# A change to a kernel

A Trainium2 kernel in Tile for eight cores. Each change is traced through the code before it is run; then its result is given, and at the end why.

## The inputs

From the reference program:

~~~python
D_MODEL = 1024
BATCH = 1
SEQ = 2048
DEPTH = 1
FOURIER_WIDTH = D_MODEL // 2
FOURIER_GROUPS = 4
FOURIER_GROUP_CH = FOURIER_WIDTH // FOURIER_GROUPS
SSM_WIDTH = D_MODEL // 2
SSM_GROUP_CH = 16
SSM_GROUPS = SSM_WIDTH // SSM_GROUP_CH
SSM_STATE = 64
DT_MIN = 1e-3
DT_MAX = 1e-1
N_BRANCHES = 2
IN_WIDTH = FOURIER_WIDTH + SSM_WIDTH + N_BRANCHES * D_MODEL
MOE_GROUPS = 8
EXPERTS_PER_GROUP = 8
N_EXPERTS = MOE_GROUPS * EXPERTS_PER_GROUP
MOE_TOP_K = 2
D_EXPERT = D_MODEL // 2
MOE_BLOCK = 128
RMS_EPS = 1e-6
kernel_name = "hybrid_fnet_s5_hiermoe_encoder_block"
_drawn_inputs = setup_float32
def setup_float32(seed: int = 0) -> dict:
    key = jax.random.key(0)
    ks = jax.random.split(key, 24)
    f32 = jnp.float32
    def nrm(k, shape, scale):
        return jax.random.normal(k, shape, f32) * scale
    S, F, D = SSM_WIDTH, FOURIER_WIDTH, D_MODEL
    G, N, C = SSM_GROUPS, SSM_STATE, SSM_GROUP_CH
    n_idx = jnp.arange(N, dtype=f32)
    return {
        'x': nrm(ks[0], (BATCH, SEQ, D), 1.0),
        'mix_norm_g': 1.0 + nrm(ks[1], (DEPTH, D), 0.02),
        'w_in': nrm(ks[2], (DEPTH, D, IN_WIDTH), D ** -0.5),
        'w_fourier_out': nrm(ks[3], (DEPTH, F, D), F ** -0.5),
        'ssm_A_re': -0.5 + nrm(ks[4], (DEPTH, 2, G, N), 0.01),
        'ssm_A_im': math.pi * n_idx + nrm(ks[5], (DEPTH, 2, G, N), 0.01),
        'ssm_log_dt': jax.random.uniform(ks[6], (DEPTH, 2, G), f32, math.log(DT_MIN), math.log(DT_MAX)),
        'ssm_B_re': nrm(ks[7], (DEPTH, 2, G, N, C), (2 * C) ** -0.5),
        'ssm_B_im': nrm(ks[8], (DEPTH, 2, G, N, C), (2 * C) ** -0.5),
        'ssm_C_re': nrm(ks[9], (DEPTH, 2, G, C, N), N ** -0.5),
        'ssm_C_im': nrm(ks[10], (DEPTH, 2, G, C, N), N ** -0.5),
        'ssm_D': nrm(ks[11], (DEPTH, S), 1.0),
        'ssm_w_glu': nrm(ks[12], (DEPTH, S, S), S ** -0.5),
        'w_ssm_out': nrm(ks[13], (DEPTH, S, D), S ** -0.5),
        'w_out': nrm(ks[14], (DEPTH, D, D), D ** -0.5),
        'ffn_norm_g': 1.0 + nrm(ks[15], (DEPTH, D), 0.02),
        'router_group_w': nrm(ks[16], (DEPTH, D, MOE_GROUPS), D ** -0.5),
        'router_group_b': nrm(ks[17], (DEPTH, MOE_GROUPS), 0.01),
        'router_expert_w': nrm(ks[18], (DEPTH, D, N_EXPERTS), D ** -0.5),
        'router_expert_b': nrm(ks[19], (DEPTH, N_EXPERTS), 0.01),
        'expert_w_gate': nrm(ks[20], (DEPTH, N_EXPERTS, D, D_EXPERT), D ** -0.5),
        'expert_w_up': nrm(ks[21], (DEPTH, N_EXPERTS, D, D_EXPERT), D ** -0.5),
        'expert_w_down': nrm(ks[22], (DEPTH, N_EXPERTS, D_EXPERT, D), D_EXPERT ** -0.5),
        'final_norm_g': 1.0 + nrm(ks[23], (D,), 0.02),
    }
def setup_float32(seed=0):
    import zlib
    import numpy as np
    out = dict(_drawn_inputs(seed))
    spreads = {}
    factors = {'mix_norm_g': 3.353,
     'ssm_A_re': 64.0,
     'router_group_b': 37.183,
     'router_expert_b': 21.602,
     'final_norm_g': 8.453,
     'ssm_B_re': 2.814,
     'ssm_B_im': 2.72,
     'ssm_C_re': 2.7,
     'ssm_C_im': 2.8,
     'ffn_norm_g': 4.885}
    for name, (base, spread) in spreads.items():
        noise = np.random.default_rng([zlib.crc32(name.encode()), seed]).standard_normal(out[name].shape)
        drawn = base * np.exp(spread * noise) if base else spread * noise
        out[name] = __import__('jax').numpy.asarray(drawn.astype(out[name].dtype))
    for name, factor in factors.items():
        out[name] = (out[name] * factor).astype(out[name].dtype)
    return out
def setup_inputs():
    return {k: jnp.asarray(v).astype(jnp.bfloat16) for k, v in setup_float32(0).items()}
~~~

## The kernel

This version passes the check below. Parts that the changes do not touch are left out, as marked.

~~~python
import math
from contextlib import ExitStack
import numpy as np
import concourse.bass as bass
import concourse.tile as tile
from concourse import mybir
from concourse.kernels.custom_comms.operand import get_peer_info
from concourse.libnrt import PhysicalAddress, logical_to_physical_core_id
_GROUPS = [list(range(8))]
F32 = mybir.dt.float32
BF = mybir.dt.bfloat16
F16 = mybir.dt.float16
U32 = mybir.dt.uint32
I32 = mybir.dt.int32
ACT = mybir.ActivationFunctionType
ALU = mybir.AluOpType
AX = mybir.AxisListType
CORES = ("core_a", "core_b", "hbm")
def input_shard_spec():
    return {
        "expert_w_gate": (None, CORES, None, None),
        "expert_w_up": (None, CORES, None, None),
# ... lines 23 to 33 left out
    def __init__(self):
        self.parts, self.at, self.w = [], {}, 0
    def add(self, name, a):
        a = np.broadcast_to(np.asarray(a, np.float64), (128, np.asarray(a).shape[-1]))
        self.at[name] = (self.w, a.shape[1])
        self.parts.append(a)
        self.w += a.shape[1]
    def array(self):
        return np.ascontiguousarray(np.concatenate(self.parts, 1).astype(np.float32))
# ... lines 43 to 87 left out
    be = 2 * np.pi * ((tau * k2) % 16) / 16
# ... lines 89 to 113 left out
def kernel(tc, ins, outs):
    nc = tc.nc
    V, S, G, T, SY = nc.vector, nc.scalar, nc.gpsimd, nc.tensor, nc.sync
# ... lines 117 to 122 left out
    with ExitStack() as es:
        def pool(name, bufs=1, **kw):
            return es.enter_context(tc.tile_pool(name=name, bufs=bufs, **kw))
# ... lines 126 to 131 left out
        def ps(shape, dt=F32, tag="mm", bufs=4, name="ps"):
            return psum.tile(shape, dt, tag=tag, bufs=bufs, name=name)
        def tpb(shape, dt=BF):
            return psum.tile(shape, dt, tag="tp", bufs=2, name="tp")
        def pre(shape, dt=F32):
            return psum.tile(shape, dt, tag="pre", bufs=2, name="pre")
        pf_s = es.enter_context(ExitStack())
        pf = pf_s.enter_context(tc.tile_pool(name="pf", bufs=1))
        pa = es.enter_context(ExitStack())
        pha = pa.enter_context(tc.tile_pool(name="pha", bufs=1, side="right"))
        pin_s = pa.enter_context(ExitStack())
        pin = pin_s.enter_context(tc.tile_pool(name="pin", bufs=1, side="right"))
        tat = con.tile([128, ta.w], F32, name="tat")
        tbt = pf.tile([128, tb.w], F32, name="tbt")
        tct = pf.tile([128, tcn.w], F32, name="tct")
        def A(n):
            o, w = ta.at[n]
            return tat[:, o:o + w]
        def B(n):
            o, w = tb.at[n]
            return tbt[:, o:o + w]
        def C(n):
            o, w = tcn.at[n]
            return tct[:, o:o + w]
        w_in = ins["w_in"]
        x = ins["x"]
        xo = own.tile([128, 2, 1024], BF, name="xo")
# ... lines 159 to 161 left out
        def in_load(i, k, eng):
            if k == 0:
                wu_.append(ring.tile([128, 8, 512], BF, tag="w", name="wui"))
            eng.dma_start(out=wu_[-1][:, k:k + 4], in_=w_in[0, k * 128:k * 128 + 512, i * 512:i * 512 + 512].rearrange("(k p) c -> p k c", p=128))
        in_load(1, 0, SY)
        SY.dma_start(out=xo[:], in_=x[0, bass.ds(pid * 256, 256), :].rearrange("(h p) d -> p h d", p=128))
        vec = pin.tile([16, 128], BF, name="vec")
        S.dma_start(out=vec[0:8, :], in_=ins["mix_norm_g"][0, :].rearrange("(k p) -> k p", p=128))
        S.dma_start(out=vec[8:16, :], in_=ins["ffn_norm_g"][0, :].rearrange("(k p) -> k p", p=128))
        araw = pin.tile([8, 2, 2, 64], BF, name="araw")
        craw = pin.tile([128, 2, 2, 64], BF, name="craw")
        braw = pin.tile([128, 2, 8, 16], BF, name="braw")
        ldt = pin.tile([128, 8], BF, name="ldt")
        draw = pin.tile([4, 8, 16], BF, name="draw")
# ... lines 176 to 190 left out
        rnk = con.tile([128, 1], F32, name="rnk")
        V.tensor_copy(out=rnk[:], in_=C("rank"))
        xall = nc.dram_tensor("xall", [2048, 1024], BF)
        zacc = nc.dram_tensor("zacc", [2176, 1024], BF)
        fence = nc.dram_tensor("fence", [32, 16], BF)
        oall = [nc.dram_tensor(f"oall{h}", [1024, 1024], BF) for h in range(2)]
        zero = con.tile([128, 512], BF, name="zero")
        V.memset(zero[:], 0.0)
        def warm(n):
            wp = ps([128, 512])
            for _ in range(n):
                T.matmul(wp[:], zero[:, 0:128], zero[:], start=True, stop=True)
        warm(16)
        ident = A("ident")
        identb = con.tile([128, 128], BF, name="identb")
        V.tensor_copy(out=identb[:], in_=ident)
        onesf = con.tile([128, 128], F32, name="onesf")
        G.memset(onesf[:], 1.0)
        mhalf = con.tile([128, 16], F32, name="mhalf")
        G.memset(mhalf[:], -0.5)
        def rstd(out, in_, n, width):
            G.tensor_scalar(out=out, in0=in_, scalar1=1.0 / n, scalar2=1e-6, op0=ALU.mult, op1=ALU.add)
            G.tensor_tensor(out=out, in0=out, in1=mhalf[:, 0:width], op=ALU.pow)
        MAGIC = 12582912.0
        def frac8(out, tmp):
            V.tensor_scalar(out=tmp, in0=out, scalar1=MAGIC, scalar2=None, op0=ALU.add)
            V.tensor_scalar(out=tmp, in0=tmp, scalar1=MAGIC, scalar2=None, op0=ALU.subtract)
            V.tensor_tensor(out=out, in0=out, in1=tmp, op=ALU.subtract)
        def frac(out, in_, tmp):
            V.tensor_scalar(out=tmp, in0=in_, scalar1=MAGIC, scalar2=MAGIC, op0=ALU.add, op1=ALU.subtract)
            V.tensor_tensor(out=out, in0=in_, in1=tmp, op=ALU.subtract)
        def sin(out, in_, scale=6.2831845):
            S.activation(out=out, in_=in_, func=ACT.Sin, scale=scale)
        def cos(out, in_):
            V.scalar_tensor_tensor(out=in_, in0=in_, scalar=-1.0, in1=in_, op0=ALU.mult, op1=ALU.max)
            S.activation(out=out, in_=in_, func=ACT.Sin, scale=-6.2831845, bias=A("hpi"))
        early = es.enter_context(ExitStack())
        early.enter_context(tc.manual_schedule(engines={mybir.EngineType.PE, mybir.EngineType.DVE, mybir.EngineType.Activation}))
        first = own.tile([128, 1], F32, name="first")
        S.activation(out=first[:], in_=onesf[:, 0:1], func=ACT.Square)
        gps = pre([128, 16], BF)
        T.transpose(gps[:], vec[:], identb[0:16, 0:16])
        gT = con.tile([128, 16], F32, name="gT")
        V.tensor_copy(out=gT[:], in_=gps[:])
        hg = gat.tile([128, 8, 2, 256], BF, tag="hg", name="hg")
        sso = own.tile([128, 2], F32, name="sso")
        invo = own.tile([128, 2], F32, name="invo")
# ... lines 238 to 247 left out
        for h in range(2):
            junk = pin.tile([128, 1024], BF, tag="junk", bufs=1, name="junk")
# ... lines 250 to 252 left out
        us = pin.tile([128, 8, 2, 64], F32, tag="io", bufs=3, name="us")
        fs = pin.tile([128, 8, 2, 64], F32, tag="io", bufs=3, name="fs")
        uf = pin.tile([128, 4, 256], F32, tag="io", bufs=3, name="uf")
        usd = nc.dram_tensor("usd", [2048, 64], F32)
        ufd = nc.dram_tensor("ufd", [2048, 64], F32)
        US = pha.tile([128, 4, 16, 16], F32, name="US")
        UF = pf.tile([128, 8, 16, 8], F32, name="UF")
        def columns(dst, raw, dram, src, cw):
            view = dram[:, :].rearrange("(r h p) c -> p r h c", h=2, p=128)
            with tc.collective(replica_groups=_GROUPS, shared_outs=[dram[:, :]], sems=1) as cc:
                inc = cc.remote_dma_broadcast_einops(view, src[:], remote_sem=cc.sems[0], rearrange="R P S H C -> S P R H C")
                cc.wait_inc(cc.sems[0], inc, acquire=[dram[:, :]])
# ... lines 265 to 270 left out
        usr = pin.tile([128, 16, 64], F32, tag="io", bufs=3, name="usr")
        ufr = pin.tile([128, 16, 64], F32, tag="io", bufs=3, name="ufr")
# ... lines 273 to 287 left out
        invb = own.tile([128, 256], F32, name="invb")
        ibp = ps([128, 256])
        for h in range(2):
            dgt = own.tile([128, 128], F32, tag="dgt", bufs=2, name="dgt")
            V.tensor_scalar(out=dgt[:], in0=ident, scalar1=invo[:, h:h + 1], scalar2=None, op0=ALU.mult)
            T.matmul(ibp[:, h * 128:h * 128 + 128], onesf[:], dgt[:], start=True, stop=True)
        V.tensor_copy(out=invb[:], in_=ibp[:])
# ... lines 295 to 299 left out
        at = pin.tile([128, 2, 8], F32, name="at")
        V.tensor_copy(out=at[:], in_=aps[:].rearrange("p (r e) -> p r e", r=2))
        ar, ai = at[:, 0, :], at[:, 1, :]
        dt = pin.tile([128, 8], F32, name="dt")
        S.activation(out=dt[:], in_=ldt[:], func=ACT.Exp)
        lr = pin.tile([128, 8], F32, name="lr")
        lrc = pin.tile([128, 8], F32, name="lrc")
        r1 = pin.tile([128, 8], F32, name="r1")
        t8 = pin.tile([128, 8], F32, name="t8")
        V.tensor_tensor(out=lr[:], in0=ar, in1=dt[:], op=ALU.mult)
        V.tensor_scalar(out=lrc[:], in0=lr[:], scalar1=-18.0, scalar2=None, op0=ALU.max)
        V.scalar_tensor_tensor(out=r1[:], in0=ai, scalar=1.0 / (2 * math.pi), in1=dt[:], op0=ALU.mult, op1=ALU.mult)
        frac8(r1[:], t8[:])
        rad = pha.tile([128, 8], F32, name="rad")
        S.activation(out=rad[:], in_=lr[:], func=ACT.Exp, scale=16.0)
        one = pin.tile([128, 8, 8], F32, name="one")
        k1 = lambda i: one[:, i, :]
        S.activation(out=k1(0), in_=lr[:], func=ACT.Exp)
        ex = pin.tile([128, 2, 4, 48], F32, name="ex")
        qa = pin.tile([128, 2, 4, 48], F32, name="qa")
        qb = pin.tile([128, 2, 4, 48], F32, name="qb")
        qt = pin.tile([128, 2, 4, 48], F32, name="qt")
        qt2 = pin.tile([128, 2, 4, 48], F32, name="qt2")
# ... lines 323 to 325 left out
        V.tensor_tensor(out=ex[:, :, :, 0:32], in0=dg3(lr[:], 32), in1=kv("kk", 0, 32), op=ALU.mult)
        V.tensor_tensor(out=ex[:, :, :, 32:48], in0=dg3(lrc[:], 16), in1=kv("kk", 32, 48), op=ALU.mult)
        S.activation(out=fl(ex[:]), in_=fl(ex[:]), func=ACT.Exp)
        V.tensor_tensor(out=qt[:], in0=dg3(r1[:], 48), in1=kv("kk", 0, 48), op=ALU.mult)
# ... lines 330 to 335 left out
        V.tensor_copy(out=k1(3), in_=r1[:])
# ... lines 337 to 340 left out
        ct = pin.tile([128, 2, 8, 16], F32, name="ct")
        V.tensor_copy(out=ct[:].rearrange("p r e c -> p (r e c)"), in_=cps[:])
        dps = pre([128, 4], BF)
        T.transpose(dps[:], draw[:].rearrange("p s c -> p (s c)"), identb[0:4, 0:4])
        dcol = pin.tile([128, 4], F32, name="dcol")
        V.tensor_copy(out=dcol[:], in_=dps[:])
# ... lines 347 to 349 left out
        V.tensor_scalar(out=k1(1), in0=k1(1), scalar1=-1.0, scalar2=None, op0=ALU.add)
# ... lines 351 to 353 left out
        V.reciprocal(out=k1(3), in_=k1(3))
# ... lines 355 to 362 left out
        bt = pin.tile([128, 2, 8, 16], F32, name="bt")
        bm = pin.tile([128, 2, 8, 16], F32, name="bm")
# ... lines 365 to 372 left out
        gates = gat.tile([128, 16, 256], F32, tag="gates", name="gates")
        wgt = []
        def gate_load(q):
            wt = ring.tile([128, 8, 512], BF, tag="w", name="wgt")
            SY.dma_start(out=wt[:], in_=w_in[0, :, 1024 + q * 512:1536 + q * 512].rearrange("(k p) c -> p k c", p=128))
            wgt.append(wt)
        def gate_block(q, *halves):
            wt = wgt[q]
            for mp in halves:
# ... lines 382 to 387 left out
                gt_ = gat.tile([128, 2, 256], F32, tag="gt_", bufs=1, name="gt_")
# ... lines 389 to 401 left out
        glw = ring.tile([128, 8, 512], BF, tag="w", name="glw")
        for hl in range(2):
            SY.dma_start(out=glw[64 * hl:64 * hl + 64], in_=ins["ssm_w_glu"][0].rearrange("(k p) c -> p k c", p=64))
        sow = ring.tile([128, 4, 1024], BF, tag="w", name="sow")
# ... lines 406 to 408 left out
        V.tensor_copy(out=US[:].rearrange("p g t c -> p t g c"), in_=usr[:].rearrange("p t (g c) -> p t g c", c=16))
        S.copy(out=UF[:].rearrange("p b t c -> p t b c"), in_=ufr[:].rearrange("p t (b c) -> p t b c", c=8))
        UT = pha.tile([128, 4, 2, 128], F32, name="UT")
# ... lines 412 to 418 left out
        r16 = pin.tile([128, 8], F32, name="r16")
        V.tensor_scalar(out=r16[:], in0=r1[:], scalar1=16.0, scalar2=None, op0=ALU.mult)
        frac8(r16[:], t8[:])
        rot = pin.tile([128, 8, 128], F32, tag="s4k", bufs=4, name="rot")
        rt2 = pin.tile([128, 8, 128], F32, tag="s4k", bufs=4, name="rt2")
        cosT = pha.tile([128, 8, 128], F32, name="cosT")
        sinT = pha.tile([128, 8, 128], F32, name="sinT")
        cixb = A("cidx").rearrange("p (d c) -> p d c", d=2).unsqueeze(2).to_broadcast([128, 2, 4, 128])
        fl3 = lambda a: a.rearrange("p e c -> p (e c)")
        V.tensor_tensor(out=rot[:].rearrange("p (d g) c -> p d g c", d=2), in0=cixb, in1=dg3(r16[:], 128), op=ALU.mult)
        frac(fl3(rot[:]), fl3(rot[:]), fl3(rt2[:]))
        sin(fl3(sinT[:]), fl3(rot[:]), A("sgs"))
        cos(fl3(cosT[:]), fl3(rot[:]))
        def outer(eng, out, d, lo, hi, v, tmp, last=None):
            sh = [128, 4, hi - lo, 16]
            b1 = lambda q: q[:, d, :, lo:hi].unsqueeze(3).to_broadcast(sh)
            b2 = lambda i: v[:, i, 4 * d:4 * d + 4].unsqueeze(2).to_broadcast(sh)
            eng.tensor_tensor(out=out, in0=b1(qa), in1=b2(0), op=ALU.mult)
            eng.tensor_tensor(out=tmp, in0=b1(qb), in1=b2(1), op=ALU.mult)
            (last or eng).tensor_tensor(out=out, in0=out, in1=tmp, op=ALU.add)
        wlT = pha.tile([128, 8, 2, 128], F32, name="wlT")
        m1 = pha.tile([128, 8, 16, 16], F32, name="m1")
        tg = pha.tile([128, 4, 2, 2, 128], F32, name="tg")
        wl = pin.tile([128, 2, 4, 16, 16], F32, name="wl")
        wn = pin.tile([128, 2, 4, 8, 16], F32, name="wn")
        mc = pin.tile([128, 2, 4, 8, 16], F32, name="mc")
        f2 = lambda a: a.rearrange("p s c -> p (s c)")
        for d in range(2):
            otg = pin.tile([128, 4, 8, 16], F32, tag="otg", bufs=1, name="otg")
            outer(G, mc[:, d], d, 40, 48, ct, otg[:])
            otv = pin.tile([128, 4, 16, 16], F32, tag="s4k", bufs=4, name="otv")
            outer(V, m1[:, 4 * d:4 * d + 4], d, 16, 32, ct, otv[:], G if d else None)
            otv = pin.tile([128, 4, 16, 16], F32, tag="s4k", bufs=4, name="otv")
            outer(V, wl[:, d], d, 0, 16, bt, otv[:])
            otg = pin.tile([128, 4, 8, 16], F32, tag="otg", bufs=1, name="otg")
# ... lines 454 to 461 left out
        for g in range(4):
# ... lines 463 to 467 left out
            ta_ = pin.tile([128, 128], F32, tag="tga", bufs=1, name="tga")
            tb_ = pin.tile([128, 128], F32, tag="tgb", bufs=1, name="tgb")
# ... lines 470 to 477 left out
        pru = pa.enter_context(tc.tile_pool(name="pru", bufs=1, side="right"))
        pf2 = pf_s.enter_context(tc.tile_pool(name="pf2", bufs=1))
        vf = pru.tile([128, 4, 129], F32, name="vf")
        vb = pru.tile([128, 4, 129], F32, name="vb")
        V.memset(vf[:, :, 0:1], 0.0)
        V.memset(vb[:, :, 128:129], 0.0)
        sh_ = pru.tile([128, 8, 128], F32, tag="sh_", name="sh_")
        eh = pru.tile([128, 8, 128], F32, tag="eh", name="eh")
        def crossed(out, in_, sl):
            for lo, hi in ((0, 64), (64, 0)):
                V.tensor_tensor(out=out[lo:lo + 64], in0=in_[hi:hi + 64], in1=sinT[hi:hi + 64, sl], op=ALU.mult)
        for hf in range(2):
# ... lines 490 to 494 left out
            tm = pru.tile([128, 4, 128], F32, tag="stm", bufs=2, name="stm")
# ... lines 496 to 498 left out
        for hf in range(2):
# ... lines 500 to 507 left out
            tm = pru.tile([128, 4, 128], F32, tag="stm", bufs=2, name="stm")
# ... lines 509 to 514 left out
        YH = pru.tile([128, 16, 2, 64], BF, tag="YH", name="YH")
        yps = [(ps, pre)[g // 2]([128, 256]) for g in range(4)]
# ... lines 517 to 523 left out
        for g in range(4):
            yg = pru.tile([128, 16, 16], F32, tag="yg", bufs=2, name="yg")
# ... lines 526 to 528 left out
        FH = pf2.tile([128, 16, 2, 64], BF, tag="FH", name="FH")
        zt = [pf2.tile([128, 4, 2, 128], F32, tag=f"zt{i}", name="zt") for i in range(2)]
        for bp in range(4):
# ... lines 532 to 535 left out
            z0 = pf2.tile([128, 2, 256], F32, tag="z0", bufs=2, name="z0")
            z1 = pf2.tile([128, 2, 256], F32, tag="z1", bufs=2, name="z1")
# ... lines 538 to 545 left out
        YT = pf2.tile([128, 8, 256], BF, name="YT")
# ... lines 547 to 553 left out
        YR = own.tile([128, 8, 256], BF, tag="YR", name="YR")
# ... lines 555 to 558 left out
        ring2 = es.enter_context(tc.tile_pool(name="ring2", bufs=9, side="right"))
# ... lines 560 to 562 left out
        for n in range(2):
            t = ring2.tile([128, 8, 512], BF, tag="w", name="wow")
# ... lines 565 to 567 left out
        def load(n):
            for i in range(len(wts), len(wts) + n):
                e, q = divmod(i, 3)
                nm, cols = (("gate", 512), ("up", 512), ("down", 1024))[q]
                t = (ring if 7 <= i % 13 < 11 else ring2).tile([128, 4096 // cols, cols], BF, tag="w", name="w" + nm)
                SY.dma_start(out=t[:], in_=ins["expert_w_" + nm][0, e].rearrange("(k p) c -> p k c", p=128))
                wts.append(t)
        load(2)
        wit = con.tile([128, 8], U32, name="wit")
        S.dma_start(out=wit[:], in_=d_wi[:, :])
        wfo = []
        def fourier_rows(i):
            t = ring.tile([128, 4, 1024], BF, tag="w", name="wfo")
            for r in range(4):
                G.indirect_dma_start(out=t[:, r, :], out_offset=None, in_=ins["w_fourier_out"][0],
                                     in_offset=bass.IndirectOffsetOnAxis(ap=wit[:, 4 * i + r:4 * i + r + 1], axis=0))
            wfo.append(t)
# ... lines 585 to 587 left out
        y32 = pf2.tile([128, 4, 256], F32, tag="y32", name="y32")
        ycp = pf2.tile([128, 4, 256], BF, tag="ycp", name="ycp")
# ... lines 590 to 602 left out
        fq = pf2.tile([128, 4, 128], F32, tag="zt0", name="fq")
        S.copy(out=fq[:, 1:4], in_=fps[1][:, 1:4])
        for f in range(2):
            fr = pf2.tile([128, 4, 128], F32, tag="z1", bufs=2, name="fr")
# ... lines 607 to 613 left out
        def glu(mp):
            gp = ps([128, 2, 256])
            for i in range(2):
                m = mp * 2 + i
                for r in range(8):
                    T.matmul(gp[:, i], glw[:, r, m * 128:m * 128 + 128], YR[:, r], start=(r == 0), stop=(r == 7))
            sg = pf2.tile([128, 2, 256], F32, tag="z0", bufs=2, name="sg")
            S.activation(out=sg[:], in_=gp[:], func=ACT.Sigmoid)
            return sg
        sgs = [glu(0)]
        FT = pf2.tile([128, 8, 256], BF, name="FT")
# ... lines 625 to 629 left out
        FR = own.tile([128, 8, 256], BF, name="FR")
# ... lines 631 to 638 left out
        ygl = pf2.tile([128, 4, 2, 256], BF, tag="FH", name="ygl")
# ... lines 640 to 645 left out
        yps = [ps([128, 2, 256]) for _ in range(4)]
        def ys_rows(m, ks):
            for k in ks:
                for hl in range(2):
                    T.matmul(yps[m // 2][:, m % 2], sow[:, k, m * 128:m * 128 + 128], ygl[:, k, hl], start=(k == 0 and hl == 0), stop=(k == 3 and hl == 1))
# ... lines 651 to 658 left out
        mid = pool("mid")
        pb = es.enter_context(ExitStack())
        phb = pb.enter_context(tc.tile_pool(name="phb", bufs=1))
        rwb = mid.tile([128, 8, 72], BF, name="rwb")
        S.dma_start(out=rwb[:, :, 0:8], in_=ins["router_group_w"][0].rearrange("(k p) c -> p k c", p=128))
        S.dma_start(out=rwb[:, :, 8:72], in_=ins["router_expert_w"][0].rearrange("(k p) c -> p k c", p=128))
        rb = mid.tile([128, 72], BF, name="rb")
        S.dma_start(out=rb[:, 0:8], in_=ins["router_group_b"][:, :].to_broadcast([128, 8]))
        S.dma_start(out=rb[:, 8:72], in_=ins["router_expert_b"][:, :].to_broadcast([128, 64]))
        g3b = mid.tile([128, 1024], BF, name="g3b")
        S.dma_start(out=g3b[:], in_=ins["final_norm_g"][:].unsqueeze(0).to_broadcast([128, 1024]))
        sc = mid.tile([128, 16], F32, name="sc")
        rw = mid.tile([128, 8, 72], F32, name="rw")
        trib = mid.tile([128, 128], BF, name="trib")
        V.tensor_copy(out=trib[:], in_=A("tri"))
        onesb = mid.tile([128, 128], BF, name="onesb")
        V.memset(onesb[:], 1.0)
        ioh = mid.tile([128, 128], F16, name="ioh")
        V.tensor_copy(out=ioh[:], in_=A("iota"))
        iota = A("iota")
        mk = [mid.tile([128, 8, 16], BF, name=f"mk{h}") for h in range(2)]
        for h in range(2):
            V.memset(mk[h][:, :, 0:8], 0.0)
        base = mid.tile([128, 2], F32, name="base")
        for h in range(2):
            V.tensor_scalar(out=base[:, h:h + 1], in0=rnk[:], scalar1=256.0, scalar2=128.0 * h, op0=ALU.mult, op1=ALU.add)
        io8r = mid.tile([128, 8], F32, name="io8r")
        V.scalar_tensor_tensor(out=io8r[:], in0=rnk[:].to_broadcast([128, 8]), scalar=8.0, in1=iota[:, 0:8], op0=ALU.mult, op1=ALU.add)
        pay = mid.tile([128, 2, 4, 8, 16], F16, name="pay")
        val = mid.tile([128, 2, 4, 16], F32, name="val")
# ... lines 689 to 691 left out
        junk2 = mid.tile([128, 1024], F32, name="junk2")
        inv2 = sc[:, 2:4]
        hnb = mid.tile([128, 2, 1024], BF, name="hnb")
        hT = gat.tile([128, 8, 256], F32, tag="hg", name="hT")
        lg = mid.tile([128, 2, 72], F32, name="lg")
        mx = mid.tile([128, 2, 8], F32, name="mx")
        ix = mid.tile([128, 2, 8], U32, name="ix")
        oneh = mid.tile([128, 2, 8], F32, name="oneh")
        nm = mid.tile([128, 2], F32, name="nm")
        sm = mid.tile([128, 2], F32, name="sm")
        ej = mid.tile([128, 2, 8], F32, name="ej")
        ep = mid.tile([128, 2, 8, 8], F32, name="ep")
        el = mid.tile([128, 2, 8], F32, name="el")
        metat = [mid.tile([128, 8], F32, name=f"metat{h}") for h in range(2)]
        for h in range(2):
            V.memset(metat[h][:], 0.0)
        ohb = mid.tile([128, 2, 8], BF, name="ohb")
        rk8 = mid.tile([128, 2, 8], F32, name="rk8")
        g8 = mid.tile([128, 2], F32, name="g8")
        eq = [mid.tile([128, 2, 8, 8], F32, name=f"eq{h}") for h in range(2)]
        tq = [mid.tile([128, 2, 8, 8], F32, name=f"tq{h}") for h in range(2)]
        psel = mid.tile([128, 2, 16], F32, name="psel")
        mall = [mid.tile([128, 8, 8], F32, name=f"mall{h}") for h in range(2)]
        wv = mid.tile([128, 2, 4], F32, name="wv")
        xv = xall[:, :].rearrange("(r h p) c -> h p r c", h=2, p=128)
        def norm2(h):
            S.activation(out=junk2[:], in_=x2[:, h, :], func=ACT.Square, accum_out=sc[:, h:h + 1])
            rstd(inv2[:, h:h + 1], sc[:, h:h + 1], 1024, 1)
            S.mul(hnb[:, h], x2[:, h, :], inv2[:, h:h + 1])
        def turn(h, kp):
            tp = ps([128, 4, 128])
            for i in range(4):
                k = 4 * kp + i
                T.transpose(tp[:, i], x2[:, h, k * 128:k * 128 + 128], ident)
            for i in range(4):
                k = 4 * kp + i
                if kp or i == 3:
                    V.tensor_scalar(out=hT[:, k, h * 128:h * 128 + 128], in0=tp[:, i], scalar1=gT[:, 8 + k:9 + k], scalar2=None, op0=ALU.mult)
                else:
                    S.mul(hT[:, k, h * 128:h * 128 + 128], tp[:, i], gT[:, 8 + k:9 + k])
        def logits(h):
            lp = ps([128, 72])
            for k in range(8):
                T.matmul(lp[:], hT[:, k, h * 128:h * 128 + 128], rw[:, k], start=(k == 0), stop=(k == 7))
            return lp
        def choose_group(h, lp):
            m = metat[h]
            V.scalar_tensor_tensor(out=lg[:, h], in0=lp[:], scalar=inv2[:, h:h + 1], in1=rb[:], op0=ALU.mult, op1=ALU.add)
            V.max(out=mx[:, h], in_=lg[:, h, 0:8])
            V.max_index(out=ix[:, h], in_max=mx[:, h], in_values=lg[:, h, 0:8])
            V.tensor_copy(out=m[:, 0:1], in_=ix[:, h, 0:1])
            V.tensor_scalar(out=oneh[:, h], in0=iota[:, 0:8], scalar1=m[:, 0:1], scalar2=None, op0=ALU.is_equal)
            S.copy(out=ohb[:, h], in_=oneh[:, h])
            S.mul(nm[:, h:h + 1], mx[:, h, 0:1], -1.0)
            S.activation(out=ej[:, h], in_=lg[:, h, 0:8], func=ACT.Exp, bias=nm[:, h:h + 1], accum_out=sm[:, h:h + 1])
            S.mul(g8[:, h:h + 1], m[:, 0:1], 8.0)
        def own_rank(h):
            rp = ps([128, 8])
            T.matmul(rp[:], trib[:], ohb[:, h], start=True, stop=True)
            return rp
# ... lines 752 to 767 left out
        def picked(h):
            me = mall[h][:, :, 1:3].rearrange("p r q -> p q r").unsqueeze(2).to_broadcast(s4)
            V.tensor_tensor(out=eq[h][:], in0=io8r[:].unsqueeze(1).unsqueeze(3).to_broadcast(s4), in1=me, op=ALU.is_equal)
            V.tensor_tensor(out=mk[h][:, :, 8:16], in0=eq[h][:, 0], in1=eq[h][:, 1], op=ALU.add)
            cs = slice(8 * h, 8 * h + 8)
            for q in range(2):
                S.copy(out=val[:, q, 1, cs], in_=mall[h][:, :, 3 + q])
                S.copy(out=val[:, q, 3, cs], in_=mall[h][:, :, 5])
        def earlier(pos):
            for j in range(8):
                T.matmul(pos[:], onesb[:], mk[0][:, :, 8 + j:9 + j].to_broadcast([128, 8, 8]), start=(j == 0), stop=False)
        def within(h, pos):
            for j in range(1, 8):
                T.matmul(pos[:], onesb[:], mk[h][:, :, 8 - j:16 - j], start=(h == 0 and j == 1), stop=False)
            T.matmul(pos[:], trib[:], mk[h][:, :, 8:16], start=False, stop=True)
        def ranks(h, pos):
            V.tensor_tensor(out=tq[h][:], in0=eq[h][:], in1=pos[:].unsqueeze(1).to_broadcast(s4), op=ALU.mult)
            V.tensor_reduce(out=psel[:, :, 8 * h:8 * h + 8], in_=tq[h][:].rearrange("p q e r -> p q r e"), axis=AX.X, op=ALU.add)
        def payload(h):
            cs = slice(8 * h, 8 * h + 8)
            s5 = [128, 4, 8, 8]
            for q in range(2):
                G.tensor_tensor(out=pay[:, q, :, :, cs], in0=eq[h][:, q].unsqueeze(1).to_broadcast(s5), in1=val[:, q, :, cs].unsqueeze(2).to_broadcast(s5), op=ALU.mult)
        def marks(h, lo, hi):
            for i in range(lo, hi):
                oh = mid.tile([128, 128], F16, tag="oh", bufs=20, name="oh")
                c, q = 8 * h + i // 2, i % 2
                (G if i % 6 == 3 else V).tensor_scalar(out=oh[:], in0=ioh[:], scalar1=psel[:, q, c:c + 1], scalar2=None, op0=ALU.is_equal)
                ohs[16 * h + i] = oh
        def slots(h, ip):
            for i in range(16):
                c, q = 8 * h + i // 2, i % 2
                T.matmul(ip[:], ohs[16 * h + i][:], pay[:, q, :, :, c], start=(h == 0 and i == 0), stop=(h == 1 and i == 15))
        mg = phb.tile([128, 8, 2, 256], BF, name="mg")
        for mp in range(4):
# ... lines 803 to 807 left out
            a_ = phb.tile([128, 2, 256], F32, tag="a_", bufs=2, name="a_")
            sl = slice(2 * mp, 2 * mp + 2)
            V.tensor_tensor(out=a_[:], in0=yp[:], in1=gates[:, sl], op=ALU.mult)
            V.tensor_tensor(out=a_[:], in0=a_[:], in1=gates[:, 8 + 2 * mp:10 + 2 * mp], op=ALU.add)
# ... lines 812 to 814 left out
        x2 = mid.tile([128, 2, 1024], F32, name="x2")
        G.tensor_copy(out=rw[:], in_=rwb[:])
        def out_rows(h, n, op_, ks):
            for k in ks:
                for hl in range(2):
                    T.matmul(op_[:], mg[:, k, hl, h * 128:h * 128 + 128], wow[n][:, k, :], start=(k == 0 and hl == 0), stop=(k == 7 and hl == 1))
        def add_x(h, n, op_):
            V.tensor_tensor(out=x2[:, h, n * 512:n * 512 + 512], in0=op_[:], in1=xo[:, h, n * 512:n * 512 + 512], op=ALU.add)
        hand.close()
        ip = pre([128, 4, 8])
# ... lines 825 to 880 left out
        phc = es.enter_context(tc.tile_pool(name="phc", bufs=1))
# ... lines 882 to 884 left out
        t3 = phc.tile([128, 2, 8, 16], F32, name="t3")
        idx = phc.tile([128, 8], U32, name="idx")
        sidx = phc.tile([128, 8], U32, name="sidx")
        coef = phc.tile([128, 8], F32, name="coef")
        sidf = phc.tile([128, 8], F32, name="sidf")
        V.tensor_copy(out=idx[:], in_=ip[:, 0])
        V.tensor_copy(out=coef[:], in_=ip[:, 1])
        V.tensor_scalar(out=sidf[:], in0=ip[:, 2], scalar1=A("nspare"), scalar2=A("spare"), op0=ALU.mult, op1=ALU.add)
# ... lines 893 to 895 left out
        CAP = 48
        pt = pre([128, 2, 8, 16])
        ga = phc.tile([128, 8, 16], BF, name="ga")
        tot = phc.tile([128, 8], F32, name="tot")
        ext = phc.tile(s3, F32, name="ext")
        ctl = phc.tile([128, 2], F32, name="ctl")
        ctli = phc.tile([128, 2], I32, name="ctli")
        cnt = phc.tile([128, 1], F32, name="cnt")
# ... lines 904 to 911 left out
        V.tensor_reduce(out=tot[:], in_=pt[:, 0], axis=AX.X, op=ALU.add)
        V.tensor_reduce(out=ctl[:, 1:2], in_=pt[:, 1].rearrange("p g c -> p (g c)"), axis=AX.X, op=ALU.max)
        V.tensor_scalar(out=ctl[:, 1:2], in0=ctl[:, 1:2], scalar1=float(CAP), scalar2=None, op0=ALU.is_gt)
        V.tensor_tensor(out=ext[:], in0=tot[:].unsqueeze(2).to_broadcast(s3), in1=thr, op=ALU.is_gt)
        V.tensor_reduce(out=ctl[:, 0:1], in_=fl2(ext[:]), axis=AX.X, op=ALU.add)
        V.tensor_copy(out=ctli[:], in_=ctl[:])
        V.tensor_tensor_scan(out=fl2(t3[:, 0]), data0=onesf[:], data1=fl2(ext[:]), initial=0.0, op0=ALU.mult, op1=ALU.add)
        V.tensor_tensor(out=ext[:], in0=ext[:], in1=t3[:, 0], op=ALU.mult)
        yif = phc.tile([128, 2], F32, name="yif")
        for h in range(2):
            V.tensor_tensor(out=yif[:, h:h + 1], in0=metat[h][:, 5:6], in1=base[:, h:h + 1], op=ALU.subtract)
            V.scalar_tensor_tensor(out=yif[:, h:h + 1], in0=metat[h][:, 0:1], scalar=128.0, in1=yif[:, h:h + 1], op0=ALU.mult, op1=ALU.add)
        def chosen(oh, h, js):
            for i, j in enumerate(js):
                V.tensor_scalar(out=oh[:, i], in0=A("slot0"), scalar1=16.0 * j, scalar2=yif[:, h:h + 1], op0=ALU.add, op1=ALU.is_equal)
        osel = phc.tile([128, 6, 128], BF, tag="ye", bufs=4, name="osel")
        for h in range(2):
            chosen(osel[:, 3 * h:3 * h + 3], h, range(3))
        behind.close()
        xga = gat.tile([128, 8, 1024], BF, tag="gates", name="xga")
        xgs = [xga[:, e] for e in range(8)]
        for e in range(8):
            G.indirect_dma_start(out=xgs[e], out_offset=None, in_=xall[:, :], in_offset=bass.IndirectOffsetOnAxis(ap=idx[:, e:e + 1], axis=0))
        def rows(e):
            tp = tpb([128, 8, 128])
            for k in range(8):
                T.transpose(tp[:, k], xgs[e][:, k * 128:k * 128 + 128], identb[:])
            xgT = phc.tile([128, 8, 128], BF, tag="xgT", bufs=2, name="xgT")
            V.tensor_tensor(out=xgT[:], in0=tp[:], in1=gT[:, 8:16].unsqueeze(2).to_broadcast([128, 8, 128]), op=ALU.mult)
            return xgT
        def gate(xgT, w):
            gp = ps([128, 4, 128])
            for m in range(4):
                for k in range(8):
                    T.matmul(gp[:, m], w[:, k, m * 128:m * 128 + 128], xgT[:, k], start=(k == 0), stop=(k == 7))
            sg = phc.tile([128, 4, 128], F32, tag="sgl", bufs=2, name="sgl")
            S.activation(out=sg[:], in_=gp[:], func=ACT.Silu)
            return sg
        def up(xgT, sg, w, step=4):
            aT = phc.tile([128, 4, 128], BF, tag="aT", bufs=2, name="aT")
            for lo in range(0, 4, step):
                up_ = ps([128, step, 128])
                for m in range(step):
                    for k in range(8):
                        T.matmul(up_[:, m], w[:, k, (lo + m) * 128:(lo + m) * 128 + 128], xgT[:, k], start=(k == 0), stop=(k == 7))
                V.tensor_tensor(out=aT[:, lo:lo + step], in0=sg[:, lo:lo + step], in1=up_[:], op=ALU.mult)
            return aT
        def down(aT, wd, cf, si, both=False):
            ye = phc.tile([128, 1024], BF, tag="ye", bufs=4, name="ye")
# ... lines 961 to 972 left out
        back_sel = own.tile([128, 6, 128], BF, tag="YR", name="back_sel")
        def turned(dst, oh, n):
            tp = tpb([128, 8, 128])
            for i in range(n):
                T.transpose(tp[:, i], oh[:, i], identb[:])
            S.copy(out=dst, in_=tp[:, 0:n])
        with tc.manual_schedule(engines={mybir.EngineType.PE}):
            SY.dma_start(out=fence[0:1, :], in_=xgs[0][0:1, 0:16])
            load(2)
            for i in range(len(wts), 24):
                SY.dma_start(out=fence[i:i + 1, :], in_=wts[i - 2][0:1, 0, 0:16])
                load(1)
            turned(back_sel[:], osel, 6)
            xT = [rows(0)]
            sg = gate(xT[0], wts[0])
            for e in range(8):
                if e < 7:
                    xT.append(rows(e + 1))
                aT = up(xT[e], sg, wts[3 * e + 1], 4 if e < 7 else 2)
                if e < 7:
                    sg = gate(xT[e + 1], wts[3 * e + 3])
                down(aT, wts[3 * e + 2], coef[:, e:e + 1], sidx[:, e:e + 1], e == 7)
            warm(23)
        more = nc.values_load(ctli[0:1, 0:1], min_val=0, max_val=120)
        crowded = nc.values_load(ctli[0:1, 1:2], min_val=0, max_val=1)
        with tc.If(more > 0):
            with tc.For_i(0, more):
                V.tensor_scalar(out=cnt[:], in0=cnt[:], scalar1=1.0, scalar2=None, op0=ALU.add)
                V.tensor_scalar(out=t3[:, 0], in0=ext[:], scalar1=cnt[:], scalar2=None, op0=ALU.is_equal)
                ej2 = phc.tile([128, 2], F32, name="ej2")
                ei = phc.tile([128, 1], I32, name="ei")
                me8 = phc.tile([128, 8], F32, name="me8")
                ps2 = phc.tile([128, 2, 16], F32, name="ps2")
                ips = phc.tile([128, 4, 8], F32, name="ips")
                ip4 = phc.tile([128, 4], F32, name="ip4")
                id2 = phc.tile([128, 2], U32, name="id2")
# ... lines 1009 to 1014 left out
                wg = ring2.tile([128, 8, 512], BF, tag="w", name="wg")
                SY.dma_start(out=wg[:], in_=ins["expert_w_gate"][0, bass.ds(er, 1)].rearrange("o (k p) c -> p (o k) c", p=128))
                wu = ring2.tile([128, 8, 512], BF, tag="w", name="wu")
                SY.dma_start(out=wu[:], in_=ins["expert_w_up"][0, bass.ds(er, 1)].rearrange("o (k p) c -> p (o k) c", p=128))
                wd = ring2.tile([128, 4, 1024], BF, tag="w", name="wd")
                SY.dma_start(out=wd[:], in_=ins["expert_w_down"][0, bass.ds(er, 1)].rearrange("o (k p) c -> p (o k) c", p=128))
                V.tensor_scalar(out=me8[:], in0=iota[:, 0:8], scalar1=ej2[:, 0:1], scalar2=None, op0=ALU.is_equal)
                V.tensor_scalar(out=ps2[:], in0=psel[:], scalar1=ej2[:, 1:2], scalar2=None, op0=ALU.subtract)
                ip = pre([128, 4, 8])
                for i in range(32):
                    c, q = i // 2, i % 2
                    oh = mid.tile([128, 128], F16, tag="oh", bufs=20, name="oh")
                    V.tensor_scalar(out=oh[:], in0=ioh[:], scalar1=ps2[:, q, c:c + 1], scalar2=None, op0=ALU.is_equal)
                    T.matmul(ip[:], oh[:], pay[:, q, :, :, c], start=(i == 0), stop=(i == 31))
                V.tensor_tensor(out=ips[:], in0=ip[:], in1=me8[:].unsqueeze(1).to_broadcast([128, 4, 8]), op=ALU.mult)
                V.tensor_reduce(out=ip4[:], in_=ips[:], axis=AX.X, op=ALU.add)
                V.tensor_copy(out=id2[:, 0:1], in_=ip4[:, 0:1])
                V.tensor_scalar(out=ej2[:, 0:1], in0=ip4[:, 2:3], scalar1=A("nspare"), scalar2=A("spare"), op0=ALU.mult, op1=ALU.add)
                V.tensor_tensor(out=id2[:, 1:2], in0=ej2[:, 0:1], in1=ip4[:, 3:4], op=ALU.add)
                G.indirect_dma_start(out=xga[:, 0], out_offset=None, in_=xall[:, :], in_offset=bass.IndirectOffsetOnAxis(ap=id2[:, 0:1], axis=0))
                xT_ = rows(0)
                down(up(xT_, gate(xT_, wg), wu), wd, ip4[:, 1:2], id2[:, 1:2])
        zv = zacc[0:2048, :].rearrange("(s h j i) c -> h s j i c", s=8, h=2, i=16)
        ybk = [[ring2.tile([128, 4, 1024], BF, tag="w", name="ybk") for _ in range(2)] for h in range(2)]
        def back(pieces):
            outs_ = [ybk[h][lo // 4][:, lo % 4:lo % 4 + hi - lo] for h, lo, hi in pieces]
            with tc.collective(replica_groups=_GROUPS, shared_outs=outs_, sems=len(pieces)) as cc:
                incs = [cc.remote_dma_broadcast_einops(outs_[i], zv[h][:, lo:hi], remote_sem=cc.sems[i], rearrange="R S J I C -> S (R I) J C")
                        for i, (h, lo, hi) in enumerate(pieces)]
                for i in range(len(pieces)):
                    cc.wait_inc(cc.sems[i], incs[i], acquire=[outs_[i]])
        def returned(h, n, sel, js):
            yp = ps([128, 512])
            for i, j in enumerate(js):
                T.matmul(yp[:], sel[:, i], ybk[h][j // 4][:, j % 4, n * 512:n * 512 + 512], start=(i == 0), stop=(i == len(js) - 1))
            return yp
        back([(h, 0, 3) for h in range(2)])
        with tc.If(crowded > 0):
            back([(h, lo, hi) for h in range(2) for lo, hi in ((3, 4), (4, 8))])
            rest = range(3, 8)
            for h in range(2):
                os2 = phc.tile([128, 5, 128], BF, tag="xgT", bufs=2, name="os2")
                chosen(os2, h, rest)
                bs2 = phc.tile([128, 5, 128], BF, tag="sgl", bufs=2, name="bs2")
# ... lines 1059 to 1062 left out
        ob = gat.tile([128, 2, 1024], BF, tag="gates", name="ob")
        xg = gat.tile([128, 2, 1024], F32, tag="hg", name="xg")
        ssq = phc.tile([128, 2, 2], F32, name="ssq")
        nrm = phc.tile([128, 2], F32, name="nrm")
        eps = phc.tile([128, 1], F32, name="eps")
        V.memset(eps[:], 1e-6)
        with tc.manual_schedule(engines={mybir.EngineType.PE, mybir.EngineType.DVE, mybir.EngineType.Activation}):
            def add_back(h, n, yp):
                c = slice(512 * n, 512 * n + 512)
                V.tensor_tensor(out=x2[:, h, c], in0=x2[:, h, c], in1=yp[:], op=ALU.add)
                S.activation(out=junk2[:, c], in_=x2[:, h, c], func=ACT.Square, accum_out=ssq[:, h, n:n + 1])
            def weigh(h, n):
                c = slice(512 * n, 512 * n + 512)
                V.tensor_tensor(out=xg[:, h, c], in0=x2[:, h, c], in1=g3b[:, c], op=ALU.mult)
            def finish(h, yps):
                add_back(h, 0, yps[0])
                add_back(h, 1, yps[1])
                weigh(h, 0)
                V.tensor_scalar(out=ssq[:, h, 0:1], in0=ssq[:, h, 0:1], scalar1=1.0 / 1024, scalar2=1e-6, op0=ALU.mult, op1=ALU.add)
                S.activation(out=nrm[:, h:h + 1], in_=ssq[:, h, 1:2], func=ACT.Sqrt, scale=1.0 / 1024, bias=ssq[:, h, 0:1])
                weigh(h, 1)
                V.reciprocal(out=nrm[:, h:h + 1], in_=nrm[:, h:h + 1])
                S.mul(ob[:, h, 0:512], xg[:, h, 0:512], nrm[:, h:h + 1])
                V.tensor_scalar(out=ob[:, h, 512:1024], in0=xg[:, h, 512:1024], scalar1=nrm[:, h:h + 1], scalar2=None, op0=ALU.mult)
            S.activation(out=nrm[:, 0:1], in_=x2[:, 0, 0:1], func=ACT.Sqrt, scale=0.0, bias=eps[:])
            for h in range(2):
                finish(h, [returned(h, n, back_sel[:, 3 * h:3 * h + 3], range(3)) for n in range(2)])
        orv = [oall[h][:, :].rearrange("(r p) c -> r p c", p=128) for h in range(2)]
        halves = ((1, 4), (4, 8))
        with tc.collective(replica_groups=_GROUPS, shared_outs=[oall[0][:, :], oall[1][:, :]], sems=5) as cc:
            for arm in tc.SwitchCoreId([mybir.EngineType.Pool], n=128):
                node = arm.node_id_4
# ... lines 1095 to 1099 left out
                if me:
                    for h in range(2):
                        cc.remote_dma(orv[h][me], ob[:, h], remote_sem=cc.sems[2 * h + me // 4], local_sem=cc.sems[4], pid=peers[me].peer_pid,
                                      routing_id=peers[me].peer_routing_id, dma_engine_mask=peers[me].peer_dma_mask)
                    cc.wait_inc(cc.sems[4], 2 * wide[me], acquire_for_writing=[ob[:, 0], ob[:, 1]], block_collective=True)
                else:
                    cc.wait_entry_barrier(synchronizes=[oall[0][:, :], oall[1][:, :]])
# ... lines 1107 to 1116 left out
~~~

## The check

Each version is built for the chip and then run in the instruction-level simulator with its race detector on. The run must end, and the outputs must be finite and agree with the reference within bounds. A version can fail by a data race, a semaphore race, a deadlock, NaN or inf, wrong values, a read of memory that it has not written, or a refusal by the build. The simulator fills memory that was never written with NaN and refuses most reads of bytes that still belong to an earlier tile. Tile gives a tile its slot at its first write; tiles of one tag take their slots in the order in which the code first writes them, while other ready work may be reordered; a deadlock over slots is found when the kernel is built. The race detector takes semaphore waits and drains, with what follows from them, as order. Queue order serves between TensorE's matmuls and transposes, except in the row-tile case below; on another engine it does not order a compute instruction's write after an earlier compute instruction's read, whatever the distance. It also counts as data races, when nothing orders them, two engines on one PSUM bank and 32-partition quadrant, reads included; two matmuls from different row tiles of one tiling mode into one bank and quadrant; and two Pool instructions in which different Q7 cores both read or both write the same 16 partitions, the cores being counted from each operand's start partition. A wait on an engine's compute instruction covers its earlier compute instructions. Most reads of SBUF or PSUM bytes last written under another tensor's name are refused, padding included.

## Change 1, to the kernel above

~~~diff
--- before.py
+++ after.py
@@ -710,7 +710,7 @@
         g8 = mid.tile([128, 2], F32, name="g8")
         eq = [mid.tile([128, 2, 8, 8], F32, name=f"eq{h}") for h in range(2)]
         tq = [mid.tile([128, 2, 8, 8], F32, name=f"tq{h}") for h in range(2)]
-        psel = mid.tile([128, 2, 16], F32, name="psel")
+        psel = mid.tile([128, 2, 16], F16, name="psel")
         mall = [mid.tile([128, 8, 8], F32, name=f"mall{h}") for h in range(2)]
         wv = mid.tile([128, 2, 4], F32, name="wv")
         xv = xall[:, :].rearrange("(r h p) c -> h p r c", h=2, p=128)
@@ -789,15 +789,17 @@
             for q in range(2):
                 G.tensor_tensor(out=pay[:, q, :, :, cs], in0=eq[h][:, q].unsqueeze(1).to_broadcast(s5), in1=val[:, q, :, cs].unsqueeze(2).to_broadcast(s5), op=ALU.mult)
         def marks(h, lo, hi):
-            for i in range(lo, hi):
-                oh = mid.tile([128, 128], F16, tag="oh", bufs=20, name="oh")
-                c, q = 8 * h + i // 2, i % 2
-                (G if i % 6 == 3 else V).tensor_scalar(out=oh[:], in0=ioh[:], scalar1=psel[:, q, c:c + 1], scalar2=None, op0=ALU.is_equal)
-                ohs[16 * h + i] = oh
+            for i in range(lo, hi, 4):
+                oh = mid.tile([128, 2, 2, 128], F16, tag="oh", bufs=5, name="oh")
+                c = 8 * h + i // 2
+                V.tensor_tensor(out=oh[:].rearrange("p c q s -> p q c s"), in0=ioh[:].unsqueeze(1).unsqueeze(1).to_broadcast([128, 2, 2, 128]),
+                                in1=psel[:, :, c:c + 2].unsqueeze(3).to_broadcast([128, 2, 2, 128]), op=ALU.is_equal)
+                for j in range(4):
+                    ohs[16 * h + i + j] = oh[:, j // 2, j % 2]
         def slots(h, ip):
             for i in range(16):
                 c, q = 8 * h + i // 2, i % 2
-                T.matmul(ip[:], ohs[16 * h + i][:], pay[:, q, :, :, c], start=(h == 0 and i == 0), stop=(h == 1 and i == 15))
+                T.matmul(ip[:], ohs[16 * h + i], pay[:, q, :, :, c], start=(h == 0 and i == 0), stop=(h == 1 and i == 15))
         mg = phb.tile([128, 8, 2, 256], BF, name="mg")
         for mp in range(4):
             yp = ps([128, 2, 256])
@@ -932,12 +934,15 @@
         xgs = [xga[:, e] for e in range(8)]
         for e in range(8):
             G.indirect_dma_start(out=xgs[e], out_offset=None, in_=xall[:, :], in_offset=bass.IndirectOffsetOnAxis(ap=idx[:, e:e + 1], axis=0))
-        def rows(e):
+        def rows(e, both=False):
             tp = tpb([128, 8, 128])
             for k in range(8):
                 T.transpose(tp[:, k], xgs[e][:, k * 128:k * 128 + 128], identb[:])
             xgT = phc.tile([128, 8, 128], BF, tag="xgT", bufs=2, name="xgT")
-            V.tensor_tensor(out=xgT[:], in0=tp[:], in1=gT[:, 8:16].unsqueeze(2).to_broadcast([128, 8, 128]), op=ALU.mult)
+            n = 5 if both else 8
+            V.tensor_tensor(out=xgT[:, 0:n], in0=tp[:, 0:n], in1=gT[:, 8:8 + n].unsqueeze(2).to_broadcast([128, n, 128]), op=ALU.mult)
+            for k in range(n, 8):
+                S.mul(xgT[:, k], tp[:, k], gT[:, 8 + k:9 + k])
             return xgT
         def gate(xgT, w):
             gp = ps([128, 4, 128])
@@ -983,7 +988,7 @@
                 SY.dma_start(out=fence[i:i + 1, :], in_=wts[i - 2][0:1, 0, 0:16])
                 load(1)
             turned(back_sel[:], osel, 6)
-            xT = [rows(0)]
+            xT = [rows(0, True)]
             sg = gate(xT[0], wts[0])
             for e in range(8):
                 if e < 7:
@@ -1023,7 +1028,7 @@
                 ip = pre([128, 4, 8])
                 for i in range(32):
                     c, q = i // 2, i % 2
-                    oh = mid.tile([128, 128], F16, tag="oh", bufs=20, name="oh")
+                    oh = mid.tile([128, 128], F16, tag="oh", bufs=5, name="oh")
                     V.tensor_scalar(out=oh[:], in0=ioh[:], scalar1=ps2[:, q, c:c + 1], scalar2=None, op0=ALU.is_equal)
                     T.matmul(ip[:], oh[:], pay[:, q, :, :, c], start=(i == 0), stop=(i == 31))
                 V.tensor_tensor(out=ips[:], in0=ip[:], in1=me8[:].unsqueeze(1).to_broadcast([128, 4, 8]), op=ALU.mult)
@@ -1074,19 +1079,28 @@
             def weigh(h, n):
                 c = slice(512 * n, 512 * n + 512)
                 V.tensor_tensor(out=xg[:, h, c], in0=x2[:, h, c], in1=g3b[:, c], op=ALU.mult)
-            def finish(h, yps):
-                add_back(h, 0, yps[0])
-                add_back(h, 1, yps[1])
-                weigh(h, 0)
+            def root(h):
                 V.tensor_scalar(out=ssq[:, h, 0:1], in0=ssq[:, h, 0:1], scalar1=1.0 / 1024, scalar2=1e-6, op0=ALU.mult, op1=ALU.add)
                 S.activation(out=nrm[:, h:h + 1], in_=ssq[:, h, 1:2], func=ACT.Sqrt, scale=1.0 / 1024, bias=ssq[:, h, 0:1])
-                weigh(h, 1)
+            def scale(h):
                 V.reciprocal(out=nrm[:, h:h + 1], in_=nrm[:, h:h + 1])
                 S.mul(ob[:, h, 0:512], xg[:, h, 0:512], nrm[:, h:h + 1])
-                V.tensor_scalar(out=ob[:, h, 512:1024], in0=xg[:, h, 512:1024], scalar1=nrm[:, h:h + 1], scalar2=None, op0=ALU.mult)
+                V.scalar_tensor_tensor(out=ob[:, h, 512:1024], in0=x2[:, h, 512:1024], scalar=nrm[:, h:h + 1], in1=g3b[:, 512:1024], op0=ALU.mult, op1=ALU.mult)
             S.activation(out=nrm[:, 0:1], in_=x2[:, 0, 0:1], func=ACT.Sqrt, scale=0.0, bias=eps[:])
-            for h in range(2):
-                finish(h, [returned(h, n, back_sel[:, 3 * h:3 * h + 3], range(3)) for n in range(2)])
+            ret = lambda h, n: returned(h, n, back_sel[:, 3 * h:3 * h + 3], range(3))
+            add_back(0, 0, ret(0, 0))
+            add_back(0, 1, ret(0, 1))
+            weigh(0, 0)
+            root(0)
+            y10, y11 = ret(1, 0), ret(1, 1)
+            c0 = slice(0, 512)
+            V.tensor_tensor(out=x2[:, 1, c0], in0=x2[:, 1, c0], in1=y10[:], op=ALU.add)
+            scale(0)
+            S.activation(out=junk2[:, c0], in_=x2[:, 1, c0], func=ACT.Square, accum_out=ssq[:, 1, 0:1])
+            add_back(1, 1, y11)
+            weigh(1, 0)
+            root(1)
+            scale(1)
         orv = [oall[h][:, :].rearrange("(r p) c -> r p c", p=128) for h in range(2)]
         halves = ((1, 4), (4, 8))
         with tc.collective(replica_groups=_GROUPS, shared_outs=[oall[0][:, :], oall[1][:, :]], sems=5) as cc:
~~~

### Trace

1. Hunks in order.
 - `psel` goes from F32 to F16, shape [128, 2, 16] in pool `mid`.
 - `marks` builds four one-hots per instruction in a [128, 2, 2, 128] F16 tile, tag `oh`, `bufs=5`, VectorE only. `slots` drops the `[:]`.
 - `rows` gains `both`: VectorE scales 5 of the 8 blocks of `tp`, ScalarE the other 3.
 - The first call becomes `rows(0, True)`.
 - The loop's `oh` takes `bufs=5`.
 - The tail is reordered: `finish` becomes `root` and `scale`. The second half of `xg` is no longer written, and `ob[:, h, 512:1024]` comes from `x2`, `nrm` and `g3b` in one VectorE instruction.

2. `psel` values. The writer is `V.tensor_reduce(out=psel[:, :, 8 * h:8 * h + 8], ..., op=ALU.add)` over `tq = eq * pos`. Does F16 lose a rank? `eq` compares eight different numbers in `io8r` with one choice, so at most one of the eight addends is nonzero. Ranks are counts over at most 2048 tokens, and F16 holds integers exactly through 2048. `ioh` is already F16 with 0..127, so the comparison stays exact. Choices of other cores give rank 0 and match slot 0, but their `pay` is multiplied by `eq` = 0, as before.

3. Build side of the same write: is an add-reduction into a 16-bit output allowed? A builder check on low-precision accumulation is among the possible failures. The other printed add-reductions (`tot`, `ctl`, `ip4`) write F32, so none shows that a 16-bit output is accepted. Whether a permission is entered in lines 117 to 122 or 126 to 131 cannot be seen, and the Trainium skill does not say. This stays an open risk. In hardware terms a 2-byte SBUF output at a 2-byte multiple is legal: `8 * h` elements is 0 or 16 bytes.

4. Other printed readers of `psel`: `V.tensor_scalar(out=ps2[:], in0=psel[:], scalar1=ej2[:, 1:2], ...)` reads F16 as a stream and writes F32, with an F32 scalar. VectorE converts to fp32, so this is sound.

5. Indices in `marks`. For h=0, i=0: c=0. The output view "p q c s" has element steps q=128, c=256, s=1. `in1` is `psel[:, q, c + c']` and `in0` is `ioh[s]`, so `oh[:, c', q]` marks choice column c+c', rank q. `ohs[j] = oh[:, j // 2, j % 2]` gives j=0 (0,0), j=1 (0,1), j=2 (1,0), j=3 (1,1). `slots` reads c = i//2, q = i%2, which agrees. Middle, h=0, i=8: c=4, entries 8..11 use columns 4 and 5. Last, h=1, i=12: c=14, entries 28..31 use columns 14 and 15; the slice 14:16 stays inside 16. Three free dims have a printed precedent in VectorE's `is_equal` that writes `eq`.

6. Does every call have `lo` and `hi` in multiples of 4? The calls are in lines 825 to 880, left out and unchanged. A bound such as 6 would build overlapping groups. The former count of 20 equals 16 + 4, which suits groups of four but proves nothing. Not decidable from the print.

7. Slots of `oh`. Old: 20 × 256 B = 5120 B. New: 5 × 1024 B = 5120 B, so no growth. Eight group tiles share five slots: groups 0..3 are half 0, group 4 is the first of half 1, and group 5 needs group 0 released by `slots(0)`'s first four matmuls. With the old tiles, tile 20 likewise needed tile 0 released. With aligned groups the new order blocks at the same place. The old tile 20 needed only matmul 0 and the new group 5 needs matmuls 0..3, all inside the same `slots(0, ip)` loop. A cycle would need a call boundary that is not visible.

8. Loop `oh`: [128, 128] F16 with the same tag and five slots. Each is written once and read by the matmul that follows, so 32 rotations free themselves. The matmul reads only the 256 bytes just written under that name.

9. `rows(0, True)`. `tp` is 8 × 128 × 2 = 2048 bytes, one bank. VectorE reads blocks 0..4 while ScalarE reads 5, 6, 7 of the same bank on all quadrants. The Trainium skill states that even two reads by these engines collide on one bank and quadrant. Is there an order? Both go through the same tile `tp`, and Tile serializes any same-bank pair of two engines within a tensor. The manual schedule there covers order on PE only and does not remove semaphores; `turn` shows the same split of a `tp` between `S.mul` and VectorE. No conflict is left.

10. Operands there: `gT[:, 8:8 + n]` is [128, 5], broadcast to [128, 5, 128]. ScalarE uses `gT[:, 13:14]` through `gT[:, 15:16]`, within the 16 columns. All eight blocks of `xgT` are written (0..4, 5, 6, 7) before `gate`'s matmuls read them. Writers on two engines simply mean two waits. The overflow loop's `rows(0)` has n=8 and an empty ScalarE loop.

11. Tail, by engine, in the hand-set order.
 - PE: ret(0,0), ret(0,1), ret(1,0), ret(1,1), using four `mm` tiles out of `bufs=4`. Earlier tenants are consumed by instructions that precede.
 - VectorE: add 00, add 01, weigh 00, scale of `ssq[:, 0, 0:1]`, add 10, reciprocal nrm0, ob0 second half, add 11, weigh 10, scale of `ssq[:, 1, 0:1]`, reciprocal nrm1, ob1 second half.
 - ScalarE: dummy Sqrt, Square 00, Square 01, Sqrt 0, mul ob0, Square 10, Square 11, Sqrt 1, mul ob1.

 Does an instruction wait on a later one? VectorE's `ssq` scale waits for Square 00; reciprocal nrm0 waits for Sqrt 0, which waits for Square 01 and that scale. ScalarE's mul ob0 waits for reciprocal nrm0, which waits for nothing after it. Square 10 needs add 10, already ahead of the reciprocal. Every dependency points backwards in the code, so no cycle forms.

12. Values. `root(h)` gives sqrt(ssq1/1024 + ssq0/1024 + 1e-6), as before. `y10` is added by the explicit instruction and squared into `ssq[:, 1, 0:1]`; `y11` goes through `add_back(1, 1, y11)`. Each half is added once. The new second half is (x2 × nrm) × g3b where it was (x2 × g3b) × nrm, a rounding difference in fp32.

13. Who reads `xg[:, h, 512:1024]`? Only the removed instruction did; `scale` reads 0:512, written by `weigh(h, 0)`. For h=0 it precedes `scale(0)`, for h=1 `scale(1)`. No unwritten byte is read. The new `scalar_tensor_tensor` takes F32 and BF SBUF tensors from partition 0 and an F32 [128, 1] scalar, which is legal. `ob` keeps its two writers and the sends still read both halves through its tile.

14. Weighing. Arithmetic, slot bytes and the tail's order close on printed lines. The riskiest new access is the shared bank in `rows(0, True)`, closed by `tp` being one tile tracked by bank. Left open are the build's view of the 16-bit `tensor_reduce`, which would come first, and the unseen `marks` bounds. Neither gives a failure that the printed lines establish. The forecast is a pass, with a build refusal as the main alternative.

Verdict before the run: it passes the check (chance of passing: 68 in 100).

### Result

The version was refused by the build.

~~~text
ValueError: Not accumulating in float32! This might be a precision bug. Fix or silence `with nc.allow_low_precision(reason=...):`
~~~

## Trying a fix

Step 3 named this risk. The message's "Not accumulating in float32!" meets `V.tensor_reduce(out=psel[:, :, 8 * h:8 * h + 8], ..., op=ALU.add)`, whose output change 1 made F16. The sum needs an F32 output; a separate F16 copy can then feed `marks`.

~~~diff
--- before.py
+++ after.py
@@ -711,5 +711,6 @@
         eq = [mid.tile([128, 2, 8, 8], F32, name=f"eq{h}") for h in range(2)]
         tq = [mid.tile([128, 2, 8, 8], F32, name=f"tq{h}") for h in range(2)]
-        psel = mid.tile([128, 2, 16], F16, name="psel")
+        psel = mid.tile([128, 2, 16], F32, name="psel")
+        pselh = mid.tile([128, 2, 16], F16, name="pselh")
         mall = [mid.tile([128, 8, 8], F32, name=f"mall{h}") for h in range(2)]
         wv = mid.tile([128, 2, 4], F32, name="wv")
@@ -784,4 +785,5 @@
             V.tensor_tensor(out=tq[h][:], in0=eq[h][:], in1=pos[:].unsqueeze(1).to_broadcast(s4), op=ALU.mult)
             V.tensor_reduce(out=psel[:, :, 8 * h:8 * h + 8], in_=tq[h][:].rearrange("p q e r -> p q r e"), axis=AX.X, op=ALU.add)
+            V.tensor_copy(out=pselh[:, :, 8 * h:8 * h + 8], in_=psel[:, :, 8 * h:8 * h + 8])
         def payload(h):
             cs = slice(8 * h, 8 * h + 8)
@@ -794,5 +796,5 @@
                 c = 8 * h + i // 2
                 V.tensor_tensor(out=oh[:].rearrange("p c q s -> p q c s"), in0=ioh[:].unsqueeze(1).unsqueeze(1).to_broadcast([128, 2, 2, 128]),
-                                in1=psel[:, :, c:c + 2].unsqueeze(3).to_broadcast([128, 2, 2, 128]), op=ALU.is_equal)
+                                in1=pselh[:, :, c:c + 2].unsqueeze(3).to_broadcast([128, 2, 2, 128]), op=ALU.is_equal)
                 for j in range(4):
                     ohs[16 * h + i + j] = oh[:, j // 2, j % 2]
~~~

The add-reduction writes F32 again, and the copy is no accumulation. Ranks through 2048 stay exact in F16, and `marks` reads columns that `ranks` has copied for the same half. `mid` grows by 64 bytes of data per partition over the passing kernel, a small risk. The refusal may have hidden others: the unseen bounds of `marks`, which must be multiples of 4, and the grouped `oh` slots. A pass is likelier. Chance of passing: 80 in 100.

The patched version passed the check.

The run confirms that an F32 sum and an F16 copy cure the fault for the check; the version was not run on a chip. `psel` itself is no longer F16, and each half gains a copy, but `marks` still reads F16. The forecast's "must be multiples of 4" is too strong: `range(lo, hi, 4)` from 0 to 6 builds entries 6 and 7 as well, with the right one-hots. "The sum needs an F32 output" is too strong as well: the message also offers `nc.allow_low_precision(reason=...)`, and by step 2 the F16 sum would be exact.

## Why change 1 failed

The deciding rule comes from the message: the builder refuses a `tensor_reduce` with `op=ALU.add` whose output is not float32 unless `nc.allow_low_precision(reason=...)` is in force. The refusal shows that no such permission covers this call. The same `tensor_reduce`, in a line that the diff does not touch, was protected before the change by the F32 declaration of the tile it writes.

On a chip. The build refuses this version, so no program exists and nothing reaches a chip.

The trace in hindsight. Step 3 found the exact place and asked the right question, then left it with "This stays an open risk"; step 14 named a build refusal as the main alternative but still forecast a pass. Step 3 noted that the other printed add-reductions write F32, yet gave too little weight to `psel` having become 16-bit. It allowed that a permission might stand in an unseen line. The printed evidence was enough to rank the refusal first: an unchanged `op=ALU.add` reduction, a changed output dtype, no `allow_low_precision` in the printed lines, and a builder check on low-precision accumulation that step 3 itself names.

Step 2's value argument is right, but it answers a different question from the builder's. The second open point, step 6's bounds of `marks`, brought no failure: the patched version keeps the same loop and calls, and only its `in1` now names `pselh`. Step 9's shared bank in `rows(0, True)` and step 11's tail order also stand in the patched version, which passed the check.

To carry over. When a tile's dtype is narrowed from F32, list every instruction that writes it, unchanged lines included, and look for an add-reduction without `nc.allow_low_precision` around it. Exact values do not satisfy the builder's check; an F32 sum followed by a copy into the narrow tile does.
